# A change to a kernel

A Trainium2 kernel in raw Bass. Each change is traced through the code before it is run; then its result is given, and at the end why.

## The inputs

From the reference program:

~~~python
D_MODEL = 1024
BATCH = 1
SEQ = 512
DEPTH = 1
DEC_BATCH = 8
DEC_SEQ = 4
PAST_LEN = 256
PAGE_SIZE = 128
HEAD_DIM = 64
H_A = 6
H_B = 6
C_GROUPS = 4
C_GROUP_DIM = 64
W_A = H_A * HEAD_DIM
W_B = H_B * HEAD_DIM
W_C = C_GROUPS * C_GROUP_DIM
MIX_WIDTH = W_A + W_B + W_C
IN_WIDTH = 3 * W_A + 3 * W_B + 2 * W_C
MOBA_BLOCK = 256
MOBA_TOPK = 3
MOBA_QBLOCK = 64
SB_QBLOCK = 128
CHUNK = 128
D_FF = 4 * D_MODEL
DEEPNORM_ALPHA = (2 * DEPTH) ** 0.25
DEEPNORM_BETA = (8 * DEPTH) ** -0.25
LN_EPS = 1e-5
kernel_name = 'hymba_moba_stickbreak_gmlp_deepnorm_step'
_drawn_inputs = setup_inputs
def setup_inputs(seed: int = 0) -> dict:
    key = jax.random.key(seed)
    ks = jax.random.split(key, 24)
    n_pages = PAST_LEN // PAGE_SIZE
    n_used = DEC_BATCH * n_pages
    n_pool = n_used + n_used // 4
    f32 = jnp.float32
    nrm = lambda k, shape, s: jax.random.normal(k, shape, f32) * s
    cshape = (DEPTH, n_pool, PAGE_SIZE, H_A, HEAD_DIM)
    cshape_b = (DEPTH, n_pool, PAGE_SIZE, H_B, HEAD_DIM)
    page_table = jax.random.permutation(ks[6], n_pool)[:n_used].astype(jnp.int32).reshape(DEC_BATCH, n_pages)
    w_in = nrm(ks[7], (DEPTH, D_MODEL, IN_WIDTH), D_MODEL ** -0.5)
    col = jnp.arange(IN_WIDTH)
    is_value = ((col >= 2 * W_A) & (col < 3 * W_A)) | ((col >= 3 * W_A + 2 * W_B) & (col < 3 * W_A + 3 * W_B))
    w_in = w_in * jnp.where(is_value, DEEPNORM_BETA, 1.0).astype(f32)
    return {
        'x_prompt': nrm(ks[0], (BATCH, SEQ, D_MODEL), 1.0),
        'x_sample': nrm(ks[1], (DEC_BATCH, DEC_SEQ, D_MODEL), 1.0),
        'cache_k_a': nrm(ks[2], cshape, 1.0),
        'cache_v_a': nrm(ks[3], cshape, 1.0),
        'cache_k_b': nrm(ks[4], cshape_b, 1.0),
        'cache_v_b': nrm(ks[5], cshape_b, 1.0),
        'page_table': page_table,
        'ln_in_g': 1.0 + nrm(ks[8], (D_MODEL,), 0.02),
        'ln_in_b': nrm(ks[9], (D_MODEL,), 0.02),
        'w_in': w_in,
        'w_out': nrm(ks[10], (DEPTH, MIX_WIDTH, D_MODEL), MIX_WIDTH ** -0.5 * DEEPNORM_BETA),
        'w_spatial': nrm(ks[11], (DEPTH, C_GROUPS, CHUNK, CHUNK), CHUNK ** -0.5),
        'b_spatial': 1.0 + nrm(ks[12], (DEPTH, C_GROUPS, CHUNK), 0.1),
        'ln_c_g': 1.0 + nrm(ks[13], (DEPTH, C_GROUPS, C_GROUP_DIM), 0.02),
        'ln_c_b': nrm(ks[14], (DEPTH, C_GROUPS, C_GROUP_DIM), 0.02),
        'ln1_g': 1.0 + nrm(ks[15], (DEPTH, D_MODEL), 0.02),
        'ln1_b': nrm(ks[16], (DEPTH, D_MODEL), 0.02),
        'w_ff1': nrm(ks[17], (DEPTH, D_MODEL, D_FF), D_MODEL ** -0.5 * DEEPNORM_BETA),
        'w_ff2': nrm(ks[18], (DEPTH, D_FF, D_MODEL), D_FF ** -0.5 * DEEPNORM_BETA),
        'ln2_g': 1.0 + nrm(ks[19], (DEPTH, D_MODEL), 0.02),
        'ln2_b': nrm(ks[20], (DEPTH, D_MODEL), 0.02),
    }
def setup_inputs(seed=0):
    import zlib
    import numpy as np
    out = dict(_drawn_inputs(seed))
    spreads = {}
    factors = {'b_spatial': 2.86,
     'ln_c_b': 2.917,
     'ln1_g': 7.824,
     'ln1_b': 7.8,
     'ln2_g': 8.055,
     'ln2_b': 8.361}
    for name, (base, spread) in spreads.items():
        noise = np.random.default_rng([zlib.crc32(name.encode()), seed]).standard_normal(out[name].shape)
        drawn = base * np.exp(spread * noise) if base else spread * noise
        out[name] = __import__('jax').numpy.asarray(drawn.astype(out[name].dtype))
    for name, factor in factors.items():
        out[name] = (out[name] * factor).astype(out[name].dtype)
    return out
~~~

## The kernel

This version passes the check below. Parts that the changes do not touch are left out, as marked.

~~~python
from contextlib import ExitStack
import numpy as np
from concourse import mybir
ALU = mybir.AluOpType
ACT = mybir.ActivationFunctionType
AX_X = mybir.AxisListType.X
F32 = mybir.dt.float32
F32R = mybir.dt.float32r
I32 = mybir.dt.int32
P = 128
D_MODEL = 1024
KT = D_MODEL // P
SEQ = 512
NB = 8
NQ = 4
NS = NB * NQ
T = SEQ + NS
QT = SEQ // P
CUT = NS + 2 * P
WIDE = (T - CUT, CUT)
SAMPLES, PROMPT = slice(0, NS), slice(NS, T)
HD = 64
H = 6
PAIRS = H // 2
W_ATT = H * HD
GROUPS = 4
W_C = GROUPS * HD
# ... lines 28 to 30 left out
CHUNK = 128
# ... lines 32 to 40 left out
SK = PAST + NS
IN_UNITS = 22
OUT_UNITS = D_MODEL // P
FG = 4
# ... lines 45 to 47 left out
STAGE = 2
RING = 4
# ... lines 50 to 55 left out
X_ORDER = (QT, *range(QT))
C_TILE = (2, 3, 0, 1)
Y_ORDER = (0, 1, QT, 2, 3)
def tile_cols(t):
    return SAMPLES if t == QT else slice(NS + P * t, NS + P * (t + 1))
def _pack(*sizes):
    at, out = 0, {}
    for name, cols in sizes:
# ... lines 64 to 66 left out
CONST, CONSTS = _pack(("ident", P), ("below_neg", P), ("upto", P), ("mean", P))
# ... lines 68 to 70 left out
def hybrid_layer(nc, x_prompt, x_sample, weights, cache_k_a, cache_v_a, cache_k_b, cache_v_b,
# ... lines 72 to 83 left out
    rows = [P] * QT + [NS]
    with ExitStack() as ctx:
        def sb(name, shape, dt=F32, to=None):
            return (to or ctx).enter_context(nc.sbuf_tensor(name, shape, dt))
        def sem(name):
            return ctx.enter_context(nc.semaphore(name))
        cst = sb("cst", [P, CONSTS])
        h_hi = sb("h_hi", [P, KT, T], F32R)
        h_lo = sb("h_lo", [P, KT, T], F32R)
        m_hi = sb("m_hi", [P, KT, T], F32R)
        m_lo = sb("m_lo", [P, KT, T], F32R)
        w_raw = sb("w_raw", [P, STAGE, KT * P])
        w_hi = sb("w_hi", [P, RING, KT * P], F32R)
        w_lo = sb("w_lo", [P, RING, KT * P], F32R)
        lnp = sb("lnp", [P, 4, KT])
        eps = sb("eps", [P, 1])
        warm = sb("warm", [P, 1])
        qbd = [sb(f"qbd{y}", [P, NB, PAIRS, 32]) for y in range(2)]
# ... lines 102 to 114 left out
        xin = sb("xin", [P, QT + 1, D_MODEL], to=ph)
        x_n = sb("x_n", [P, KT, T], to=ph)
        dist = sb("dist", [P, SEQ], to=ph)
        x_st = sb("x_st", [P, QT + 1, 12], to=ph)
        x_mv = sb("x_mv", [P, QT + 1, 2], to=ph)
        x_sd = sb("x_sd", [P, QT + 1], to=ph)
        x_rs = sb("x_rs", [P, QT + 1], to=ph)
        x_sh = sb("x_sh", [P, QT + 1], to=ph)
# ... lines 123 to 139 left out
        left = sb("left", [P, 2, SEQ], to=pr)
# ... lines 141 to 144 left out
        q_st = sb("q_st", [P, 2, 2, SEQ], F32R, to=pr)
# ... lines 146 to 153 left out
        wbd = sb("wbd", [NS, GROUPS, NS], to=sa)
# ... lines 155 to 177 left out
        wo_hi = sb("wo_hi", [P, OUT_UNITS - RING, KT * P], F32R, to=wo)
        wo_lo = sb("wo_lo", [P, OUT_UNITS - RING, KT * P], F32R, to=wo)
        wo.close()
        ln2 = sb("ln2", [P, 2, D_MODEL], to=ff)
        y_n = sb("y_n", [P, QT + 1, D_MODEL], to=ff)
# ... lines 183 to 188 left out
        acc = ctx.enter_context(nc.psum_tensor("acc", [P, 4, 512], F32))
        s_bank = [ctx.enter_context(nc.psum_tensor(f"s_bank{j}", [P, 512], F32)) for j in range(2)]
        t_bank = ctx.enter_context(nc.psum_tensor("t_bank", [P, 512], F32))
        o_bank = ctx.enter_context(nc.psum_tensor("o_bank", [P, 512], F32))
        def c_(name, r=P, lo=0, hi=None):
            where, t = (CONST, cst) if name in CONST else (S_CONST, s_cst)
            at, n = where[name]
            if t is s_cst and at < S_ROWS:
                t = s_rows
            elif t is s_cst:
                at -= S_ROWS
            return t[0:r, at + lo:at + (n if hi is None else hi)]
        def ident(r):
            return c_("ident", r, 0, r)
        x_loaded = [sem(f"x_loaded{j}") for j in range(QT + 1)]
        const_loaded, const2_loaded, s_const_loaded = sem("const_loaded"), sem("const2_loaded"), sem("s_const_loaded")
        pages_loaded = sem("pages_loaded")
        x_stat = sem("x_stat")
        x_std = sem("x_std")
# ... lines 208 to 216 stand in the diff
        hi_done, lo_done = sem("hi_done"), sem("lo_done")
        half_done = sem("half_done")
        acc_act, acc_dve = sem("acc_act"), sem("acc_dve")
        z_copied, q_copied = sem("z_copied"), sem("q_copied")
        q_stack_hi, q_stack_lo = sem("q_stack_hi"), sem("q_stack_lo")
        k_stack_hi, k_stack_lo = sem("k_stack_hi"), sem("k_stack_lo")
# ... lines 223 to 270 left out
        y_std = sem("y_std")
        y_rec = sem("y_rec")
        y_copied = sem("y_copied")
        y_pool_scaled, y_pool_done = sem("y_pool_scaled"), sem("y_pool_done")
        y_centred, y_dve_done = sem("y_centred"), sem("y_dve_done")
# ... lines 276 to 284 stand in the diff
            i, s = divmod(n, 8)
            return i, s, s // 2, s % 2, P * (s // 2 + 1)
        OWN = (slice(0, HD), slice(HD, P))
        Q_PARTS = (slice(0, 2 * P), slice(2 * P, SEQ))
        def k_st(i):
            return (m_hi, m_lo)[i % 2][:, 6:8, PROMPT]
        def pt_bank(n):
            return t_bank[:, :] if n % 2 == 0 else acc[:, 2, :]
        def y_banks(o):
            return ((s_bank[0][:, :], s_bank[1][:, :]), (t_bank[:, :], o_bank[:, :]),
                    (acc[:, 2, :], acc[:, 3, :]))[o % 3]
        def last_bank(q):
            return acc[:, q % (4 if q < KT else 2), 0:WIDE[1 - q // KT]]
        TURNS = [(0, 0), (0, 1), (1, 0), (1, 1), (2, 0), (2, 1), (3, 0), (4, 0), (3, 1), (4, 1)]
        def turned(o, j):
            return TURNS.index((o, j)) + 1
# ... lines 301 to 303 left out
        def keys_sem(n):
            return kp_loaded[K_SLOT[n]], 16 * PAGES * (K_SLOT[:n].count(K_SLOT[n]) + 1)
        def values_of(gi, b4, pg):
            if (gi, b4) in V_IN_KEYS:
                return keys_of(V_IN_KEYS[gi, b4])[:, pg].rearrange("p c k -> p (c k)")
            if gi == 1:
                return w_raw[:, b4, W_ATT * pg:W_ATT * (pg + 1)]
# ... lines 311 to 313 left out
        def halves(hf):
            return (slice(CUT, T), slice(0, CUT))[hf]
# ... lines 316 to 326 left out
        OUT_ORDER = [(0, m) for m in range(RING)] + [(1, 0)] + [(0, m) for m in range(RING, KT)] \
# ... lines 328 to 345 left out
        def _(sp):
            at, n = CONST["ident"]
            for t in X_ORDER[:2]:
                sp.dma_start(x_rows_sb(t), x_rows[t]).then_inc(x_loaded[t], 16)
            sp.dma_start(cst[:, at:at + n], consts[:, at:at + n]).then_inc(const_loaded, 16)
            sp.dma_start(lnp[:, :, :], ln_cols).then_inc(const_loaded, 16)
            for t in X_ORDER[2:]:
# ... lines 353 to 385 left out
            for u in range(IN_UNITS + 1, IN_UNITS + RING):
# ... lines 387 to 402 left out
            sp.wait_ge(lo_done, IN_UNITS + RING)
# ... lines 404 to 424 left out
            for u in range(IN_UNITS + RING, FF0):
                load_first(u)
            def segment(kind, par, prev, c):
                for j in range(FG):
                    load_unit(c["unit"] + j, (FF0 + j) % STAGE, c["unit"] + (j - STAGE + 1))
            mlp(sp, segment)
            for j, row in enumerate((ln2_g, ln2_b)):
                sp.dma_start(ln2[:, j, :], row.to_broadcast([P, D_MODEL])).then_inc(ln2_loaded, 16)
            def store(o, j, done, count):
                t = Y_ORDER[o]
                dst = y_prompt[0, P * t:P * (t + 1), :] if t < QT else y_sample.rearrange("b t d -> (b t) d")
                sp.wait_ge(done, count)
                sp.dma_start(dst[:, 512 * j:512 * (j + 1)],
                             y_n[0:rows[t], o, 512 * j:512 * (j + 1)]).then_inc(y_written, 16)
# ... lines 439 to 444 left out
            store(4, 1, y_dve_done, 4)
            sp.wait_ge(y_written, 16 * 2 * (QT + 1))
            for j in range(2):
                sp.wait_ge(kv_out[j], 16 * 6)
            sp.wait_ge(samples_written, 16 * 5)
        @block.gpsimd
        def _(pool):
            def lo_part(slot, stage, u):
                pool.wait_ge(hi_done, u + 1)
                for a in range(0, KT * P, 2 * P):
                    part = slice(a, a + 2 * P)
                    op = pool.tensor_tensor(w_lo[:, slot, part], w_raw[:, stage, part],
                                            w_hi[:, slot, part].bitcast(F32), ALU.subtract)
                op.then_inc(lo_done, 1)
# ... lines 459 to 471 stand in the diff
            for h in range(H):
                pool.tensor_scalar(sid_r[:, h, :], c_("ident"), SLOPES[h], None, ALU.mult).then_inc(bias_ready, 1)
            lo_part(3, 3 % STAGE, 3)
            pool.tensor_copy(id_r[:, :], c_("ident")).then_inc(bias_ready, 1)
            pool.tensor_copy(below_r[:, :], c_("below_neg")).then_inc(bias_ready, 1)
            def keep_samples(i):
                y, p = divmod(i, PAIRS)
                if i == 0:
                    pool.wait_ge(zeroed, 3)
                pool.wait_ge(acc_act, 3 * i + 3)
                pool.wait_ge(acc_dve, 3 * i + 3)
                for h in range(2):
                    r = slice(HD * h, HD * (h + 1))
                    pool.tensor_copy(qbd[y][r, :, p, 8 * p + NQ * h:8 * p + NQ * (h + 1)],
                                     z_q[i % 2][r, SAMPLES].rearrange("d (b q) -> d b q", q=NQ)).then_inc(q_copied, 1)
                    pool.wait_ge(q_copied, 2 * i + h + 1)
                pool.tensor_copy(k_new[y][:, p, :], z_kv[i % 2][:, 0, SAMPLES]).then_inc(z_copied, 1)
            for u in range(4, IN_UNITS + RING):
                lo_part(u % RING, u % STAGE, u)
                if u in (10, 12):
                    pool.wait_ge(s_const_loaded, 32)
                    a = 2 * ((u - 10) // 2)
                    src = c_("s_bias" if a == 0 else "s_neg")
                    pool.tensor_copy(sb_r[:, a:a + 2, :], src.rearrange("p (g k) -> p g k", k=SK)).then_inc(sb_ready, 1)
                if u >= 7 and (u - 7) % 3 == 0 and (u - 7) // 3 < 6:
                    pool.wait_ge(lo_done, u + 1)
# ... lines 498 to 501 left out
            for j, row in enumerate((lnc_g, lnc_b)):
# ... lines 503 to 508 left out
            pool.wait_ge(wbd_zero, 1)
            for b in range(NB):
                pool.dma_start(wbd[NQ * b:NQ * (b + 1), :, NQ * b:NQ * (b + 1)],
                               w_spatial[0:NQ, :, 0:NQ]).then_inc(g_loaded, 16)
            pool.wait_ge(g_loaded, 16 * (3 + GROUPS + NB))
            for g in range(GROUPS):
                pool.tensor_tensor(wsp[:, g, :], wsp[:, g, :], c_("upto"), ALU.mult).then_inc(wsp_ready, 1)
                pool.tensor_tensor(wbd[:, g, :], wbd[:, g, :], c_("s_chunk", NS), ALU.mult).then_inc(wsp_ready, 1)
            for u in range(IN_UNITS + RING, FF0):
                pool.wait_ge(hi_done, u + 1)
                for a in range(0, KT * P, 2 * P):
                    part = slice(a, a + 2 * P)
                    op = pool.tensor_tensor(wo_lo[:, u - IN_UNITS - RING, part], w_raw[:, u % STAGE, part],
                                            wo_hi[:, u - IN_UNITS - RING, part].bitcast(F32), ALU.subtract)
                op.then_inc(lo_done, 1)
            for u in range(FF0, FF0 + RING):
                lo_part(u % RING, u % STAGE, u)
            pool.wait_ge(mean_copied, 2)
            for k in range(DVE_CENTRES, KT):
                pool.tensor_tensor(res[:, k, halves(1)], res[:, k, halves(1)], mean_b[:, halves(1)],
                                   ALU.subtract).then_inc(centred_pool, 1)
            pool.wait_ge(norm1_lo, 2 * KT)
            for k in range(KT):
                pool.tensor_scalar(res[:, k, :], res[:, k, :], lnp[:, 3, k:k + 1], ALPHA, ALU.add,
                                   ALU.mult).then_inc(res_scaled, 1)
            first = [True]
            def segment(kind, par, prev, c):
# ... lines 536 to 538 left out
                for j in range(FG):
                    lo_part((FF0 + j) % RING, (FF0 + j) % STAGE, c["unit"] + j)
            mlp(pool, segment)
            pool.wait_ge(ln2_loaded, 32)
            for n in range(6):
                o, j = n // 2, (1, 0)[n % 2]
                r, cols = rows[Y_ORDER[o]], slice(512 * j, 512 * (j + 1))
                y = y_n[0:r, o, cols]
                pool.wait_ge(y_copied, n + 1)
                pool.tensor_tensor(y, y, ln2[0:r, 0, cols], ALU.mult).then_inc(y_pool_scaled, 1)
                pool.wait_ge(y_pool_scaled, n + 1)
                pool.tensor_tensor(y, y, ln2[0:r, 1, cols], ALU.add).then_inc(y_pool_done, 1)
        @block.scalar
        def _(act):
            def hi_part(slot, stage, u, used, loaded):
                if used is not None:
                    act.wait_ge(half_done, used)
# ... lines 556 to 595 stand in the diff
                if i >= 2 and j == 0:
                    act.wait_ge(z_copied, i - 1)
                    act.wait_ge(q_stack_lo, 8 * (i - 1))
                if i >= 2 and j == 1:
                    act.wait_ge(k_stack_lo, 2 * (i - 1))
                if j == 0:
                    act.activation(z_q[i % 2][:, halves(0)], src, ACT.Copy, scale=SCALE).then_inc(acc_act, 1)
                else:
                    act.activation(z_kv[i % 2][:, j - 1, halves(0)], src, ACT.Copy).then_inc(acc_act, 1)
            def stack_q_hi(i, part):
                cols = Q_PARTS[part]
                act.wait_ge(acc_act, 3 * i + 1)
                act.wait_ge(acc_dve, 3 * i + 1)
                if i:
                    act.wait_ge(s_ready, 8 * (i - 1) + 4 * (part + 1))
                for h in range(2):
                    src = z_q[i % 2][OWN[h], NS + cols.start:NS + cols.stop]
                    for order in range(2):
                        act.activation(q_st[OWN[h ^ order], h, order, cols], src, ACT.Copy).then_inc(q_stack_hi, 1)
            def stack_k_hi(i):
                act.wait_ge(acc_act, 3 * i + 2)
                act.wait_ge(acc_dve, 3 * i + 2)
                for h in range(2):
                    act.activation(k_st(i)[OWN[h], h, :], z_kv[i % 2][OWN[h], 0, PROMPT], ACT.Copy).then_inc(k_stack_hi, 1)
            for u in range(3):
                read_half(u)
                hi_unit(u + RING)
                if u == 0:
                    stack_q_hi(0, 0)
                elif u == 1:
# ... lines 626 to 628 left out
            def probs(n):
# ... lines 630 to 633 left out
                else:
                    act.wait_ge(s_ready, n + 1)
                    act.wait_ge(p_scaled, n - 1)
                    act.activation(keep[:, b, 0:L], s_bank[b][:, 0:L], ACT.Sigmoid, scale=-1.0)
                if n >= 3:
                    act.wait_ge(pt_ready, n - 2)
                if i < PAIRS:
                    act.activation(prob[:, n % 3, 0:L], s_bank[b][:, 0:L], ACT.Exp, bias=nmx[:, b:b + 1],
                                   accum_out=rsum[:, b:b + 1]).then_inc(p_written, 1)
                else:
                    act.activation(prob[:, n % 3, 0:L], s_bank[b][:, 0:L], ACT.Sigmoid).then_inc(p_written, 1)
            def keep_turned(n):
                i, s, t, h, L = item(n)
                act.wait_ge(pt_ready, n + 1)
                act.activation(prob_t[h][:, t * (t + 1) // 2:(t + 1) * (t + 2) // 2, :],
                               pt_bank(n)[:, 0:L].rearrange("p (k q) -> p k q", q=P), ACT.Copy).then_inc(pt_read, 1)
            for n in range(ITEMS + 4):
# ... lines 651 to 653 left out
                if n < ITEMS and s < 2:
# ... lines 655 to 658 left out
                    dst = (k_tok, v_tok)[s][i % 2]
                    act.activation(dst[:, :, :], acc[:, 3, :], ACT.Copy).then_inc(kv_act, 1)
                    act.wait_ge(kv_act, 2 * i + s + 1)
                    act.dma_start(kv_prompt[y][s][:, :, P * p:P * (p + 1)], dst[:, :, :]).then_inc(kv_out[i % 2], 16)
# ... lines 663 to 752 left out
            def squares(hf):
                for k in range(KT):
# ... lines 755 to 760 left out
                    act.activation(sq[:, k, 0:WIDE[hf]], res[:, k, halves(hf)], ACT.Square).then_inc(sq_done, 1)
            def std(hf):
                act.wait_ge(var_ready, hf + 1)
                act.activation(sd_b[:, halves(hf)], (t_bank, o_bank)[hf][:, 0:WIDE[hf]], ACT.Sqrt,
                               bias=eps[:, 0:1]).then_inc(std_done, 1)
            def affine(hf):
                for k in range(KT):
                    act.wait_ge(scaled, KT * hf + k + 1)
                    act.activation(h_hi[:, k, halves(hf)], res[:, k, halves(hf)], ACT.Identity,
                                   bias=lnp[:, 3, k:k + 1]).then_inc(norm1_hi, 1)
# ... lines 771 to 778 left out
            def segment(kind, par, prev, c):
# ... lines 780 to 788 left out
                for j in range(FG):
                    if kind == "up" and prev is not None:
                        act.wait_ge(half_done, (c["tile"] + j) * 2 + 1)
                        act.wait_ge(hid_squared, c["up"] * FG + (j - 3))
                        act.activation(relu[:, j, halves(0)], acc[:, 2 * (j % 2), 0:WIDE[0]],
                                       ACT.Relu).then_inc(acc_act, 1)
# ... lines 795 to 797 left out
                    if isinstance(u, int) and u + RING >= UNITS:
                        continue
                    used = j + 1 + UPS if prev is None else 2 * (j + 1) if kind == "up" else 4 * (j + 1)
                    hi_part((FF0 + j) % RING, (FF0 + j) % STAGE, u + RING, c["tile"] * 2 + used,
                            c["unit"] * (16 // STAGE) + 16 * ((j + RING) // STAGE + 1))
            mlp(act, segment)
            for o in range(QT + 1):
                r = rows[Y_ORDER[o]]
                act.wait_ge(y_aggregated, o + 1)
                act.activation(y_sd[0:r, o:o + 1], y_mv[0:r, o, 1:2], ACT.Sqrt, bias=eps[0:r, 0:1]).then_inc(y_std, 1)
# ... lines 808 to 810 left out
                for j in (1, 0):
                    act.activation(y_n[0:r, o, 512 * j:512 * (j + 1)], y_banks(o)[j][0:r, :], ACT.Identity,
                                   bias=y_sh[0:r, o:o + 1], scale=y_rs[0:r, o:o + 1]).then_inc(y_copied, 1)
        @block.vector
        def _(dve):
            def x_scale(o):
                t = X_ORDER[o]
                r = rows[t]
                dve.wait_ge(x_std, o + 1)
                dve.reciprocal(x_rs[0:r, t:t + 1], x_sd[0:r, t:t + 1]).then_inc(x_factors, 1)
# ... lines 821 to 827 stand in the diff
                    dve.bn_stats(x_st[0:r, t, 6 * j:6 * j + 6],
# ... lines 829 to 860 stand in the diff
                if i >= 2 and j == 0:
                    dve.wait_ge(z_copied, i - 1)
                    dve.wait_ge(q_stack_hi, 8 * (i - 1))
                if i >= 2 and j == 1:
                    dve.wait_ge(k_stack_hi, 2 * (i - 1))
                if j == 0:
                    dve.tensor_scalar(z_q[i % 2][:, halves(1)], src, SCALE, None, ALU.mult).then_inc(acc_dve, 1)
                else:
                    dve.tensor_copy(z_kv[i % 2][:, j - 1, halves(1)], src).then_inc(acc_dve, 1)
            def stack_q_lo(i, part):
                cols = Q_PARTS[part]
                for h in range(2):
                    dve.wait_ge(q_stack_hi, 8 * i + 4 * part + 2 * h + 1)
                    z = z_q[i % 2][OWN[h], NS + cols.start:NS + cols.stop]
                    hi = q_st[OWN[h], h, 0, cols].bitcast(F32)
                    for order in range(2):
                        dve.tensor_tensor(q_st[OWN[1 - (h ^ order)], h, order, cols], z, hi,
                                          ALU.subtract).then_inc(q_stack_lo, 1)
            def stack_k_lo(i):
                for h in range(2):
                    dve.wait_ge(k_stack_hi, 2 * i + h + 1)
                    dve.tensor_tensor(k_st(i)[OWN[1 - h], h, :], z_kv[i % 2][OWN[h], 0, PROMPT],
                                      k_st(i)[OWN[h], h, :].bitcast(F32), ALU.subtract).then_inc(k_stack_lo, 1)
# ... lines 884 to 889 left out
            def row_max(n):
# ... lines 891 to 893 left out
                dve.tensor_reduce(mx[:, b:b + 1], s_bank[b][:, 0:L], AX_X, ALU.max).then_inc(row_maxed, 1)
                dve.wait_ge(row_maxed, n + 1)
                dve.tensor_scalar(nmx[:, b:b + 1], mx[:, b:b + 1], -1.0, None, ALU.mult).then_inc(max_ready, 1)
            def normalise(n):
# ... lines 898 to 902 left out
                dve.tensor_scalar(prob[:, n % 3, 0:L], prob[:, n % 3, 0:L], rinv[:, b:b + 1], None,
                                  ALU.mult).then_inc(p_scaled, 1)
            def stick(n):
# ... lines 906 to 909 left out
                dve.tensor_tensor_scan(left[:, b, 0:L][:, ::-1], back, back, 1.0, ALU.mult,
                                       ALU.min).then_inc(stick_left, 1)
                dve.wait_ge(stick_left, n - 8 * PAIRS + 1)
                dve.tensor_tensor(prob[:, n % 3, 0:L - 1], prob[:, n % 3, 0:L - 1], left[:, b, 1:L],
                                  ALU.mult).then_inc(p_scaled, 1)
            dve.wait_ge(const2_loaded, 32)
            for n in range(ITEMS + 4):
# ... lines 917 to 921 left out
                elif 8 * PAIRS < n <= ITEMS:
                    stick(n - 1)
                if n < ITEMS and s == 2:
                    y, p = divmod(i, PAIRS)
                    dve.wait_ge(kv_turned, 3 * i + 3)
                    dve.tensor_copy(kv_new[y][:, :, P * p:P * (p + 1)],
                                    acc[0:NS, 3, 0:2 * P].rearrange("t (w c) -> t w c", w=2)).then_inc(kv_new_ready, 1)
# ... lines 929 to 947 left out
            def s_max(g):
                dve.wait_ge(s_scores_done, g + 1)
                at = 4 * g
# ... lines 951 to 993 left out
            for gi in range(1, 5):
# ... lines 995 to 1009 left out
                dst = slice(16 * grp, 16 * (grp + 1))
# ... lines 1011 to 1116 left out
            def norm2_centre(o, j):
                cols = slice(512 * j, 512 * (j + 1))
                dve.scalar_tensor_tensor(y_n[:, o, cols], y_banks(o)[j], y_mv[:, o, 0:1], ln2[:, 0, cols],
                                         ALU.subtract, ALU.mult).then_inc(y_centred, 1)
            def norm2_finish(o, j, centred_count):
                cols = slice(512 * j, 512 * (j + 1))
# ... lines 1123 to 1125 left out
            def segment(kind, par, prev, c):
                if kind == "up" and prev is None:
# ... lines 1128 to 1130 left out
                    def relu_second(j):
                        dve.wait_ge(half_done, 2 * c["tile"] + UPS + j + 1)
                        dve.tensor_scalar(relu[:, j, halves(1)], acc[:, 2 * (j % 2) + 1, 0:WIDE[1]], 0.0, None,
                                          ALU.max).then_inc(acc_dve, 1)
# ... lines 1135 to 1137 left out
                    for j in range(UPS):
# ... lines 1139 to 1142 left out
                        dve.wait_ge(acc_dve, c["dve"] + j + 1)
                        up_tile(j, par, halves(1), hid_squared, j + 1, hid_hi_done, j + 1).then_inc(hid_lo_done, 1)
                elif kind == "up":
                    for j in range(UPS):
                        done = c["up"] * FG + (j + 1)
                        dve.wait_ge(half_done, (c["tile"] + j) * 2 + 2)
                        dve.tensor_scalar(relu[:, j, halves(1)], acc[:, 2 * (j % 2) + 1, 0:WIDE[1]], 0.0, None,
                                          ALU.max).then_inc(acc_dve, 1)
                        dve.wait_ge(acc_act, c["act"] + (j + 1))
                        dve.wait_ge(acc_dve, c["dve"] + (j + 1))
                        up_tile(j, par, slice(0, T), hid_squared, done, hid_hi_done, done).then_inc(hid_lo_done, 1)
                elif kind == "down":
                    for m in range(DOWNS):
                        for hf in range(2):
                            dve.wait_ge(half_done, (c["tile"] + m) * 2 + (hf + 1))
                            if m == 0 and hf == 0:
                                dve.wait_ge(res_scaled, KT)
                            dve.tensor_tensor(res[:, m, halves(hf)], res[:, m, halves(hf)],
                                              acc[:, 2 * (m % 2) + hf, 0:WIDE[hf]], ALU.add).then_inc(acc_dve, 1)
                else:
                    for q in range(2 * DOWNS):
                        hf, m = 1 - q // DOWNS, q % DOWNS
                        dve.wait_ge(half_done, c["tile"] * 2 + q + 1)
                        dve.tensor_tensor(res[:, m, halves(hf)], res[:, m, halves(hf)],
                                          last_bank(q), ALU.add).then_inc(acc_dve, 1)
                        if q >= DOWNS:
# ... lines 1169 to 1175 left out
                            elif step == 0:
# ... lines 1177 to 1193 left out
            dve.wait_ge(y_aggregated, 5)
            norm2_centre(4, 0)
            norm2_scale(4)
            norm2_centre(4, 1)
            dve.wait_ge(y_rec, 8)
            norm2_finish(4, 0, 3)
# ... lines 1200 to 1224 stand in the diff
                    w = (wh, wh, wl)[pas]
                    x = (hi, lo, hi)[pas]
                    last = k == len(ks) - 1 and pas == 2
                    mm = pe.matmul(out, w[:, slot, cols(k)], x[:, ks[k], halves(hf)],
                                   start=(k == 0 and pas == 0), stop=last)
                    if last:
                        mm.then_inc(half_done, 1)
            def cols(k):
                return slice(P * k, P * (k + 1))
            def in_unit(u, c):
                if c == 0:
                    pe.wait_ge(lo_done, u + 1)
                    if u:
                        pe.wait_ge(acc_act, u)
                if c == 4 and u:
                    pe.wait_ge(acc_dve, u)
# ... lines 1241 to 1255 stand in the diff
                b = n % 2
                if n >= 2:
                    pe.wait_ge(p_written, n - 1)
                if s == 0:
                    pe.wait_ge(k_stack_hi, 2 * (i + 1))
# ... lines 1261 to 1264 left out
                out = s_bank[b]
                q = q_st[:, h, :, P * t:P * (t + 1)]
                k = k_st(i)[:, h, 0:L]
                if i < PAIRS:
                    pe.matmul(out[:, 0:L], sid_r[:, 2 * i + h, :], dist_r[:, SEQ - L:SEQ], start=True, stop=False)
# ... lines 1270 to 1275 left out
            def turn_probs(n):
# ... lines 1277 to 1280 left out
                for kb in range(t + 1):
                    mm = pe.transpose(pt_bank(n)[:, P * kb:P * (kb + 1)], prob[:, n % 3, P * kb:P * (kb + 1)], ident(P))
                mm.then_inc(pt_ready, 1)
            def values(n):
# ... lines 1285 to 1290 left out
                for kb in range(t + 1):
                    for hh in range(2):
                        r = slice(HD * hh, HD * (hh + 1))
                        mm = pe.matmul(o_bank[r, P * t:P * (t + 1)], v_tok[i % 2][:, kb, r],
                                       prob_t[hh][:, t * (t + 1) // 2 + kb, :], start=(kb == 0), stop=(kb == t))
                mm.then_inc(o_ready, 1)
            def turn_kv(i, s):
                src = z_kv[i % 2]
                if s == 0:
                    pe.wait_ge(acc_act, 3 * i + 3)
                    pe.wait_ge(acc_dve, 3 * i + 3)
# ... lines 1302 to 1305 left out
                if s < 2:
                    for t in range(QT):
                        mm = pe.transpose(acc[:, 3, P * t:P * (t + 1)], src[:, s, tile_cols(t)], ident(P))
                else:
                    for w in range(2):
                        mm = pe.transpose(acc[0:NS, 3, P * w:P * (w + 1)], src[:, w, SAMPLES], ident(P))
                mm.then_inc(kv_turned, 1)
            fill = [(u, c) for u in range(3, IN_UNITS) for c in range(8)]
            for n in range(ITEMS + 4):
                i, s = divmod(n, 8)
                if n < ITEMS:
                    if s == 0:
                        pe.wait_ge(acc_act, 3 * i + 2)
                        pe.wait_ge(acc_dve, 3 * i + 2)
                    scores(n)
                for uc in fill[3 * n:3 * n + 1]:
                    in_unit(*uc)
# ... lines 1323 to 1355 left out
            for t in range(QT):
                for ct in range(2):
                    mm = pe.transpose(acc[:, t // 2, W_C * (t % 2) + P * ct:W_C * (t % 2) + P * (ct + 1)],
                                      z_c[:, 2 + ct, tile_cols(t)], ident(P))
            mm.then_inc(vt_ready, 1)
            def s_scores(gi):
# ... lines 1362 to 1370 left out
                for new in range(2):
                    for p in range(PAIRS):
                        for b4 in range(4):
                            out = t_bank[32 * b4:32 * (b4 + 1), slice(PAST, SK) if new else slice(0, PAST)]
                            keys = k_new[y][:, p, :] if new else keys_of(4 * gi + b4)[:, :, p, :]
                            mm = pe.matmul(out, qbd[y][:, 4 * grp + b4, p, :], keys, start=False,
# ... lines 1377 to 1387 left out
            def s_values(g):
# ... lines 1389 to 1392 left out
                for pg in range(PAGES + 1):
                    for b4 in range(4):
# ... lines 1395 to 1400 left out
                        else:
                            mm = pe.matmul(s_bank[0][r, 0:W_ATT], s_pt[0:NS, 2, r], kv_new[y][:, 1, :], start=False,
                                           stop=True, tile_position=(0, 32 * b4))
                mm.then_inc(s_values_done, 1)
            def s_pick(g):
# ... lines 1406 to 1410 left out
                for p in range(PAIRS):
                    mm = pe.matmul(s_bank[1][:, 16 * p:16 * (p + 1)], s_own[:, P * p:P * (p + 1)], c_("s_pick"),
                                   start=True, stop=True)
                mm.then_inc(s_picked, 1)
            def mix_rows():
                pe.wait_ge(v_steps, 8)
                pe.wait_ge(wsp_ready, 2 * GROUPS)
                for j in range(2):
                    for ch in range(QT):
                        for g2 in range(2):
                            g = 2 * j + g2
                            mm = pe.matmul(acc[HD * g2:HD * (g2 + 1), j, CHUNK * ch:CHUNK * (ch + 1)],
                                           vt[:, ch, HD * g:HD * (g + 1)], wsp[:, g, :], start=True, stop=True)
                    mm.then_inc(mix_ready, 1)
            def mix_samples():
                pe.wait_ge(s_lo_done, 3)
                for j in range(2):
                    for g2 in range(2):
                        g = 2 * j + g2
                        mm = pe.matmul(s_bank[1][HD * g2:HD * (g2 + 1), 64 + NS * j:64 + NS * (j + 1)],
# ... lines 1431 to 1434 left out
            for ct in range(2):
                mm = pe.transpose(acc[0:NS, 0, P * ct:P * (ct + 1)], z_c[:, 2 + ct, SAMPLES], ident(P))
# ... lines 1437 to 1541 left out
            def turn_stream(o, j, ms=range(4)):
                t = Y_ORDER[o]
                for m in ms:
                    mm = pe.transpose(y_banks(o)[j][0:rows[t], P * m:P * (m + 1)],
# ... lines 1546 to 1555 left out
def constants():
    c = np.zeros((P, CONSTS + SEQ), np.float32)
    s = np.zeros((P, S_CONSTS), np.float32)
    def put(name, a):
        to, where = (c, CONST) if name in CONST else (s, S_CONST)
        at, n = where[name]
# ... lines 1562 to 1575 left out
    for grp in range(2):
        at = np.arange(grp * SK, (grp + 1) * SK)
        own = (new >= 0) & (new // NQ == 4 * grp + b)
# ... lines 1579 to 1588 left out
def split_units(w_in, w_out, w_ff1, w_ff2):
    def columns(w, at, n=P):
# ... lines 1591 to 1599 left out
    def down(g):
        rows = w_ff2[P * FG * g:P * FG * (g + 1)]
# ... lines 1602 to 1646 left out
~~~

## The check

Each version is built for the chip and then run in the instruction-level simulator with its race detector on. The run must end, and the outputs must be finite and agree with the reference within bounds. A version can fail by a data race, a semaphore race, a deadlock, NaN or inf, wrong values, a read of memory that it has not written, or a refusal by the build. The simulator fills memory that was never written with NaN and refuses most reads of bytes that still belong to an earlier tile.

## Change 1, to the kernel above

~~~diff
--- before.py
+++ after.py
@@ -208,9 +208,9 @@
         x_factors = sem("x_factors")
         x_norm, x_norm_dve = sem("x_norm"), sem("x_norm_dve")
         xt_ready = sem("xt_ready")
-        xn_even, xn_odd = sem("xn_even"), sem("xn_odd")
-        hi_even, hi_odd = sem("hi_even"), sem("hi_odd")
-        h_even, h_odd = sem("h_even"), sem("h_odd")
+        xn_dve, xn_act = sem("xn_dve"), sem("xn_act")
+        x_hi, x_lo = sem("x_hi"), sem("x_lo")
+        w0_lo = sem("w0_lo")
         zeroed = sem("zeroed")
         bias_ready, sb_ready = sem("bias_ready"), sem("sb_ready")
         w_loaded = [sem(f"w_loaded{j}") for j in range(STAGE)]
@@ -276,9 +276,12 @@
         y_written = sem("y_written")
         def x_rows_sb(t):
             return xin[0:rows[t], t, :]
-        def xt_banks(k):
-            a, b = ((acc[:, 2, :], acc[:, 3, :]), (t_bank[:, :], o_bank[:, :]))[k % 2]
-            return a[:, 0:SEQ], b[:, 0:NS]
+        def x_step(q):
+            hf, k = 1 - q // KT, q % KT
+            bank = (s_bank[0], s_bank[1], t_bank, o_bank)[q % 4]
+            return hf, k, bank[:, 0:WIDE[hf]], q % 4 == 3
+        def first_bank(u, hf):
+            return acc[:, 2 * (u % 2) + hf if u < 2 else hf, 0:WIDE[hf]]
         def out_bank(q):
             return acc[:, (q + 2) % 4, 0:WIDE[OUT_ORDER[q][0]]]
         def item(n):
@@ -459,13 +462,14 @@
             pool.memset(eps[:, :], EPS).then_inc(zeroed, 1)
             for y in range(2):
                 pool.memset(qbd[y][:, :, :, :], 0.0).then_inc(zeroed, 1)
-            lo_part(0, 0, 0)
-            for k in range(0, KT, 2):
-                pool.wait_ge(hi_even, k // 2 + 1)
-                pool.tensor_tensor(h_lo[:, k, :], x_n[:, k, :], h_hi[:, k, :].bitcast(F32),
-                                   ALU.subtract).then_inc(h_even, 1)
-                if k == 0:
-                    lo_part(1, 1 % STAGE, 1)
+            pool.wait_ge(w_loaded[0], 16)
+            pool.tensor_copy(w_hi[:, 0, :], w_raw[:, 0, :]).then_inc(hi_done, 1)
+            pool.wait_ge(hi_done, 1)
+            for a in range(4):
+                part = slice(2 * P * a, 2 * P * (a + 1))
+                pool.tensor_tensor(w_lo[:, 0, part], w_raw[:, 0, part], w_hi[:, 0, part].bitcast(F32),
+                                   ALU.subtract).then_inc(w0_lo if a < 3 else lo_done, 1)
+            lo_part(1, 1, 1)
             lo_part(2, 2 % STAGE, 2)
             pool.wait_ge(const2_loaded, 32)
             pool.tensor_copy(dist_r[:, :], dist[:, :]).then_inc(bias_ready, 1)
@@ -556,40 +560,50 @@
                 act.wait_ge(w_loaded[stage], loaded)
                 act.activation(w_hi[:, slot, :], w_raw[:, stage, :], ACT.Copy).then_inc(hi_done, 1)
             def hi_unit(u):
-                hi_part(u % RING, u % STAGE, u, 2 * (u - RING + 1) if u >= RING else None, 16 * (u // STAGE + 1))
+                hi_part(u % RING, u % STAGE, u, max(3, 2 * (u - RING + 1)), 16 * (u // STAGE + 1))
             act.wait_ge(zeroed, 1)
             act.activation(warm[:, :], eps[:, :], ACT.Sqrt)
-            for o in range(QT + 2):
-                if o <= QT:
-                    t = X_ORDER[o]
-                    r = rows[t]
-                    act.wait_ge(x_stat, 3 * (o + 1))
-                    act.activation(x_sd[0:r, t:t + 1], x_mv[0:r, t, 1:2], ACT.Sqrt,
-                                   bias=eps[0:r, 0:1]).then_inc(x_std, 1)
-                if o == QT + 1:
-                    hi_unit(0)
-                elif o:
-                    t = X_ORDER[o - 1]
-                    r = rows[t]
-                    act.wait_ge(x_factors, 2 * o)
-                    act.activation(xin[0:r, t, :], xin[0:r, t, :], ACT.Identity, bias=x_sh[0:r, t:t + 1],
-                                   scale=x_rs[0:r, t:t + 1]).then_inc(x_norm, 1)
+            def x_std_step(o):
+                t = X_ORDER[o]
+                r = rows[t]
+                act.wait_ge(x_stat, 3 * (o + 1))
+                act.activation(x_sd[0:r, t:t + 1], x_mv[0:r, t, 1:2], ACT.Sqrt,
+                               bias=eps[0:r, 0:1]).then_inc(x_std, 1)
+            def x_normal(o, cols):
+                t = X_ORDER[o]
+                r = rows[t]
+                act.wait_ge(x_factors, 2 * (o + 1))
+                act.activation(xin[0:r, t, cols], xin[0:r, t, cols], ACT.Identity, bias=x_sh[0:r, t:t + 1],
+                               scale=x_rs[0:r, t:t + 1]).then_inc(x_norm, 1)
+            def x_high(q):
+                hf, k, bank, own = x_step(q)
+                act.wait_ge(xt_ready, q + 1)
+                act.activation(h_hi[:, k, halves(hf)], bank, ACT.Identity, bias=lnp[:, 1, k:k + 1],
+                               scale=lnp[:, 0, k:k + 1]).then_inc(x_hi, 1)
+                if own:
+                    act.activation(x_n[:, k, halves(hf)], bank, ACT.Identity, bias=lnp[:, 1, k:k + 1],
+                                   scale=lnp[:, 0, k:k + 1]).then_inc(xn_act, 1)
+            for o in range(2):
+                x_std_step(o)
+                x_normal(o, slice(0, D_MODEL))
+            x_std_step(2)
+            x_normal(2, slice(0, D_MODEL // 2))
+            x_normal(2, slice(D_MODEL // 2, D_MODEL))
+            x_std_step(3)
             act.wait_ge(const_loaded, 32)
-            for k in range(1, KT, 2):
-                act.wait_ge(xt_ready, k + 1)
-                for dst, src in zip((PROMPT, SAMPLES), xt_banks(k)):
-                    act.activation(x_n[:, k, dst], src, ACT.Identity, bias=lnp[:, 1, k:k + 1],
-                                   scale=lnp[:, 0, k:k + 1]).then_inc(xn_odd, 1)
-                act.wait_ge(xn_odd, k + 1)
-                act.activation(h_hi[:, k, :], x_n[:, k, :], ACT.Copy).then_inc(hi_odd, 1)
-                if k == 1:
-                    hi_unit(1)
-            hi_unit(2)
-            hi_unit(3)
+            for q in range(2 * KT):
+                x_high(q)
+                if q == 1:
+                    x_normal(3, slice(0, D_MODEL))
+                if q in (3, 9, 13):
+                    hi_part((1, 2, 3)[(3, 9, 13).index(q)], (1, 0, 1)[(3, 9, 13).index(q)],
+                            (1, 2, 3)[(3, 9, 13).index(q)], None, (16, 32, 32)[(3, 9, 13).index(q)])
+                if q == 4:
+                    x_std_step(4)
             def read_half(u):
                 i, j = divmod(u, 3)
-                act.wait_ge(half_done, 2 * u + 1)
-                src = acc[:, 0, 0:WIDE[0]]
+                act.wait_ge(half_done, 2 * u + 1 if u >= 3 else (3, 4, 6)[u])
+                src = acc[:, 0, 0:WIDE[0]] if u >= 3 else first_bank(u, 0)
                 if u >= 18:
                     act.activation(z_c[:, C_TILE[u - 18], halves(0)], src, ACT.Copy).then_inc(acc_act, 1)
                     return
@@ -821,7 +835,8 @@
                 dve.wait_ge(x_factors, 2 * o + 1)
                 dve.scalar_tensor_tensor(x_sh[0:r, t:t + 1], x_mv[0:r, t, 0:1], -1.0, x_rs[0:r, t:t + 1],
                                          ALU.mult, ALU.mult).then_inc(x_factors, 1)
-            for o, t in enumerate(X_ORDER):
+            def x_stats(o):
+                t = X_ORDER[o]
                 r = rows[t]
                 dve.wait_ge(x_loaded[t], 16)
                 for j in range(2):
@@ -829,32 +844,44 @@
                                  xin[0:r, t, 512 * j:512 * (j + 1)]).then_inc(x_stat, 1)
                 dve.wait_ge(x_stat, 3 * o + 2)
                 dve.bn_aggr(x_mv[0:r, t, :], x_st[0:r, t, :]).then_inc(x_stat, 1)
-                if o:
-                    x_scale(o - 1)
-            x_scale(QT)
-            dve.wait_ge(x_factors, 2 * (QT + 1))
-            t = X_ORDER[QT]
-            dve.tensor_scalar(xin[:, t, :], xin[:, t, :], x_rs[:, t:t + 1], x_sh[:, t:t + 1], ALU.mult,
-                              ALU.add).then_inc(x_norm_dve, 1)
+            def x_value(q):
+                hf, k, bank, other = x_step(q)
+                if not other:
+                    dve.wait_ge(xt_ready, q + 1)
+                    dve.tensor_scalar(x_n[:, k, halves(hf)], bank, lnp[:, 0, k:k + 1], lnp[:, 1, k:k + 1],
+                                      ALU.mult, ALU.add).then_inc(xn_dve, 1)
+            def x_rest(q):
+                hf, k, bank, other = x_step(q)
+                dve.wait_ge(x_hi, q + 1)
+                if other:
+                    dve.wait_ge(xn_act, q // 4 + 1)
+                else:
+                    dve.wait_ge(xn_dve, q - q // 4 + 1)
+                dve.tensor_tensor(h_lo[:, k, halves(hf)], x_n[:, k, halves(hf)],
+                                  h_hi[:, k, halves(hf)].bitcast(F32), ALU.subtract).then_inc(x_lo, 1)
+            for o in range(3):
+                x_stats(o)
+                x_scale(o)
+            x_stats(3)
             dve.wait_ge(const_loaded, 32)
-            def x_odd(k):
-                dve.wait_ge(hi_odd, (k + 1) // 2)
-                dve.tensor_tensor(h_lo[:, k, :], x_n[:, k, :], h_hi[:, k, :].bitcast(F32),
-                                  ALU.subtract).then_inc(h_odd, 1)
-            for k in range(0, KT, 2):
-                dve.wait_ge(xt_ready, k + 1)
-                for dst, src in zip((PROMPT, SAMPLES), xt_banks(k)):
-                    dve.tensor_scalar(x_n[:, k, dst], src, lnp[:, 0, k:k + 1], lnp[:, 1, k:k + 1],
-                                      ALU.mult, ALU.add).then_inc(xn_even, 1)
-                dve.wait_ge(xn_even, k + 2)
-                dve.tensor_copy(h_hi[:, k, :], x_n[:, k, :]).then_inc(hi_even, 1)
-                if k >= 2:
-                    x_odd(k - 1)
-            x_odd(KT - 1)
+            x_value(0)
+            x_scale(3)
+            for q in range(2 * KT):
+                if q + 1 < 2 * KT:
+                    x_value(q + 1)
+                x_rest(q)
+                if q == 4:
+                    x_stats(4)
+                if q == 5:
+                    x_scale(4)
+                    dve.wait_ge(x_factors, 2 * (QT + 1))
+                    t = X_ORDER[QT]
+                    dve.tensor_scalar(xin[:, t, :], xin[:, t, :], x_rs[:, t:t + 1], x_sh[:, t:t + 1], ALU.mult,
+                                      ALU.add).then_inc(x_norm_dve, 1)
             def read_half(u):
                 i, j = divmod(u, 3)
-                dve.wait_ge(half_done, 2 * u + 2)
-                src = acc[:, 1, 0:WIDE[1]]
+                dve.wait_ge(half_done, 2 * u + 2 if u >= 3 else (1, 2, 5)[u])
+                src = acc[:, 1, 0:WIDE[1]] if u >= 3 else first_bank(u, 1)
                 if u >= 18:
                     dve.tensor_copy(z_c[:, C_TILE[u - 18], halves(1)], src).then_inc(acc_dve, 1)
                     return
@@ -1200,25 +1227,25 @@
             norm2_finish(4, 1, 4)
         @block.tensor
         def _(pe):
-            def turn_x(k, ts=range(QT + 1)):
-                if k >= 2:
-                    pe.wait_ge((xn_even, xn_odd)[k % 2], 2 * (k // 2))
-                main, rest = xt_banks(k)
-                for t in ts:
-                    if k == 0:
-                        pe.wait_ge(*((x_norm, X_ORDER.index(t) + 1) if t != X_ORDER[-1] else (x_norm_dve, 1)))
-                    if t < QT:
-                        pe.transpose(main[:, P * t:P * (t + 1)], xin[:, t, P * k:P * (k + 1)], ident(P))
-                    else:
-                        pe.transpose(rest, xin[0:NS, QT, P * k:P * (k + 1)], ident(NS)).then_inc(xt_ready, 1)
+            def spin(count):
+                zeros = qbd[0][:, :, :, :].rearrange("p b c q -> p (b c q)")
+                for _ in range(count):
+                    pe.matmul(acc[:, 0, :], zeros[:, 0:P], zeros[:, 0:SEQ], start=True, stop=True)
+            def turn_x(q, t):
+                hf, k, bank, _ = x_step(q)
+                at = 0 if t == QT else NS + P * t if t < 2 else P * (t - 2)
+                mm = pe.transpose(bank[:, at:at + rows[t]], xin[0:rows[t], t, P * k:P * (k + 1)], ident(rows[t]))
+                if t in (1, 3):
+                    mm.then_inc(xt_ready, 1)
+            pe.wait_ge(zeroed, 2)
+            spin(4)
             pe.wait_ge(const_loaded, 32)
-            for t in range(QT - 1):
-                for k in range(2):
-                    turn_x(k, (t,))
-            for k in range(2):
-                turn_x(k, (QT - 1, QT))
-            for k in range(2, 6):
-                turn_x(k)
+            for o, t in enumerate((QT, 0, 1)):
+                pe.wait_ge(x_norm, o + 1)
+                for q in range(4):
+                    turn_x(q, t)
+                if o == 1:
+                    spin(1)
             def product(wh, wl, slot, cols, hi, lo, ks, out, hf, part=slice(None)):
                 work = [(k, pas) for k in range(len(ks)) for pas in range(3)]
                 for k, pas in work[part]:
@@ -1241,15 +1268,42 @@
                 hf = c // 4
                 product(w_hi, w_lo, u % RING, cols, h_hi, h_lo, range(KT), acc[:, hf, 0:WIDE[hf]], hf,
                         slice(6 * (c % 4), 6 * (c % 4 + 1)))
-            for u in range(3):
-                for c in range(8):
-                    if u == 0 and c < 4:
-                        pe.wait_ge(h_even, c + 1)
-                        pe.wait_ge(h_odd, c + 1)
-                    in_unit(u, c)
-                    if u == 0 and c == 0:
-                        turn_x(6)
-                        turn_x(7)
+            def first_unit(u, q):
+                hf, k, _, _ = x_step(q)
+                product(w_hi, w_lo, u, cols, h_hi, h_lo, range(KT), first_bank(u, hf), hf, slice(3 * k, 3 * k + 3))
+            def turn_next(q):
+                if q == 4:
+                    pe.wait_ge(x_norm, 4)
+                if q == KT:
+                    pe.wait_ge(x_norm, 5)
+                    pe.wait_ge(x_norm_dve, 1)
+                for t in (QT, 0, 1) if q < KT else (2, 3):
+                    turn_x(q, t)
+            for q in range(KT):
+                pe.wait_ge(x_lo, q + 1)
+                if q % 2 == 0:
+                    pe.wait_ge(*((w0_lo, q // 2 + 1) if q < 6 else (lo_done, 1)))
+                first_unit(0, q)
+                turn_next(q + 4)
+                if q == 4:
+                    pe.wait_ge(lo_done, 2)
+                if q >= 4:
+                    first_unit(1, q - 4)
+            for q in range(4, KT):
+                first_unit(1, q)
+                pe.wait_ge(x_lo, KT + q - 3)
+                turn_next(q + 8)
+            for q in range(KT, 2 * KT):
+                pe.wait_ge(x_lo, q + 1)
+                first_unit(0, q)
+                first_unit(1, q)
+            pe.wait_ge(lo_done, 3)
+            pe.wait_ge(acc_dve, 1)
+            for q in range(KT):
+                first_unit(2, q)
+            pe.wait_ge(acc_act, 1)
+            for q in range(KT, 2 * KT):
+                first_unit(2, q)
             pe.wait_ge(bias_ready, H + 3)
             def scores(n):
                 i, s, t, h, L = item(n)
~~~

### Trace

1. The hunks in order.
- Semaphores: `xn_even/odd`, `hi_even/odd` and `h_even/odd` give way to `xn_dve`, `xn_act`, `x_hi`, `x_lo` and `w0_lo`.
- Helpers: `x_step(q)` rotates `s_bank[0]`, `s_bank[1]`, `t_bank`, `o_bank`. `first_bank(u, hf)` puts unit 0 in acc banks 0/1, unit 1 in 2/3 and unit 2 in 0/1.
- Pool: unit 0's `w_hi` copy moves here with `hi_done`. Its four low parts increment `w0_lo` three times, then `lo_done`.
- Scalar: normalisation is reordered, `x_high` writes `h_hi` (and `x_n` for q%4==3), `hi_part` for units 1 to 3 comes after q = 3, 9, 13, and `hi_unit` and `read_half` counts change.
- Vector: `x_stats`, `x_value`, `x_rest`, and `read_half` counts (1, 2, 5).
- Tensor: `spin`, split `turn_x`, and interleaved `first_unit` for units 0 to 2.

2. Shapes. CUT = 32+256 = 288, T = 544, WIDE = (256, 288). For q<8, hf = 1 and tiles QT, 0, 1 land at 0, 32, 160, ending at 288. For q>=8, tiles 2 and 3 land at 0 and 128, ending at 256. These match `halves(hf)`, and only t = 1 or 3 increments `xt_ready`. All three pieces are therefore in PSUM at count q+1, as MATMULs complete in program order.

3. Is `xin` normalised before each transpose? `x_norm` goes 1, 2, 3 and 4 (two halves of tile 1), then 5 (tile 2). The opening loop waits 1, 2, 3, and q 0..3 use columns 0..511, which is the first half. q = 4 waits 4. q = 8 waits 5 and `x_norm_dve` 1. These waits cover every read.

4. Reuse of the rotating banks. Turn 4 refills bank 0 after `x_lo >= 1`; `x_rest(0)` waited `x_hi` 1 and `xn_dve` 1, so both readers are finished. Turn 8 follows `x_lo >= 5`. Turns 12..15 follow `x_lo` 9..12. For q = 3 the difference waits `xn_act` 1. For q = 4 the DVE count is 4-1+1 = 4, and q = 4 is the fourth value that engine writes. Writer against reader is ordered.

5. Readers of one bank. For q = 0, `x_high(0)` and `x_value(0)` wait only for `xt_ready` 1, then read `s_bank[0]` from ScalarE and VectorE with nothing between. The Trainium skill's PSUM page says read against read on one bank and quadrant is also a collision. The removed code kept each `xt_banks(k)` pair to one engine. Two engines reading one bank is new on twelve of sixteen steps; whether the simulator's detector counts two reads is not shown.

6. Product counts. `slice(3*k, 3*k+3)` is the three passes of one k, start on k = 0, last on k = 7. `half_done` comes as unit 0 hf1 = 1, unit 1 hf1 = 2, unit 0 hf0 = 3, unit 1 hf0 = 4, unit 2 hf1 = 5, unit 2 hf0 = 6. ACT waits (3, 4, 6) and DVE (1, 2, 5), which agree. Interleaved groups use different banks, so no start flag clears another group's bits.

7. Bank and slot reuse. Unit 2 hf1 rewrites acc 1 after `acc_dve` 1, and hf0 rewrites acc 0 after `acc_act` 1. Unit 3 waits for 3 of each. `hi_unit(4)` waits max(3, 2) = 3, the last read of slot 0; units 5 and 6 wait 4 and 6. Scores write `s_bank` after PE passed `x_lo` 16. None of these overlap.

8. `spin`: qbd[0] has 8*3*32 = 768 columns, `zeros[:, 0:512]` fits and fills one bank. `zeroed` 2 covers eps and qbd[0], incremented by Pool in that order. Unit 0 hf0 later starts with start=True over acc 0. Operands are fp32 SBUF, output PSUM: legal.

9. Could the crossing waits lock? ACT at q = 1 needs `x_factors` 8; DVE's `x_scale(3)` needs `x_std` 4, issued before ACT's loop. ACT at q = 4 needs `x_stat` 15; `x_stats(4)` follows `x_value(5)`, whose turn PE issues at its q = 1. PE at q = 4 needs `x_norm_dve`, from DVE's q = 5, which needs turn 6 (PE's q = 2) and `x_hi` 6, after ACT's `x_std_step(4)`. No cycle.

10. `hi_done` now has two incrementing engines. Pool runs `pool.tensor_copy(w_hi[:, 0, :], ...).then_inc(hi_done, 1)` and then `pool.wait_ge(hi_done, 1)`. ACT's `hi_part(1, 1, 1, None, 16)` after `x_high(3)` also increments `hi_done`. Is ACT's increment held until Pool's has landed, or until Pool's wait has passed?

11. ACT's chain to that increment: `used` is None, so no `half_done` wait; `w_loaded[1] >= 16`; `xt_ready >= 4`. The latter needs `zeroed` 2, `const_loaded` 32 and `x_norm` 3. `x_norm` needs `x_factors` from DVE, fed by `x_loaded`, `x_stat`, `x_std`. PE's opening turns precede its first `w0_lo` wait. `x_lo`, `w0_lo` and `lo_done` are not in this chain. Pool's only contribution is the memsets, which come before its copy. The loader lines for `w_loaded` are partly left out, but unit 1 goes to stage 1, which is empty.

12. So if `w_loaded[0]` is late, ACT may bring `hi_done` to 1 while Pool's copy runs. `pool.wait_ge(hi_done, 1)` can then be met by the wrong increment, and the subtraction reads `w_hi[:, 0, part]` without its proof of completion. Even when the copy wins in time, ACT's increment is unordered with the wait. Before the change only ACT incremented `hi_done` for all units, so its counts named units.

13. Other waits on it: `lo_part(1, 1, 1)` waits 2, which needs both increments, because unit 2's follows `x_high(9)`. That needs turn 9, after PE's `w0_lo` waits. That one is sound; only the wait for 1 is ambiguous. `lo_done` keeps a single incrementing engine.

14. Arithmetic: `h_hi` is rounded from ACT's value and `h_lo` takes `x_n - h_hi`, so a rounding difference between engines is absorbed. Any later readers of `x_n` would be in left-out lines.

15. Weighing. Data ordering, counts and progress hold in the printed lines. Two exposures remain: paired PSUM reads, whose detection is uncertain, and the `hi_done` wait for 1 that two unordered increments can meet, which is a semaphore race by the check's wording. The forecast is a semaphore race at Pool's wait for `hi_done` 1, with doubt over whether the detector sees it when Pool is early.

Verdict before the run: it fails with a semaphore race (chance of passing: 33 in 100).

### Result

The version failed with a data race.

~~~text
PsumBankConflict: PSUM bank conflict (core 0): Activation READ(s_bank0) and the earlier DVE READ(s_bank0) both use PSUM bank 4, partitions 0-31, and nothing orders them: the earlier instruction is DVE instruction #19 and engine Activation is only synchronized with DVE instructions through #18.
Prior Instruction I-2244 : DVE TensorScalarPtr wait:S[xt_ready]>=1 out=[dt.float32@x_n_set:[[4352, 128], [1, 288]]] in=[dt.float32@s_bank0_set:[[512, 128], [1, 288]], dt.float32@lnp_set:[[32, 128], [1, 1]], dt.float32@lnp_set+8:[[32, 128], [1, 1]]] op0=AluOpType.mult reverse0=False op1=AluOpType.add reverse1=False apply_transpose=False is_tensor_scalar_addr=False is_scalar_tensor_tensor=False is_tensor_tensor_scan=False negate_second_output=False  update:S[xn_dve]++1
Current Instruction I-1116 : ACT Activation wait:S[xt_ready]>=1 out=[dt.float32r@h_hi_set:[[4352, 128], [1, 288]]] in=[dt.float32@s_bank0_set:[[512, 128], [1, 288]], dt.float32@lnp_set+8:[[32, 128], [1, 1]], dt.float32@lnp_set:[[32, 128], [1, 1]], 0] func=ActivationFunctionType.Identity  update:S[x_hi]++1
~~~

## Trying a fix

Step 5 found it: I-2244 is `x_value(0)` and I-1116 `x_high(0)`, both waiting only for `xt_ready` 1 before reading bank 4. A repair must order every such pair or keep each bank's reads to one engine. Steps 10 and 12 found a second fault, the unordered `hi_done` increments, also mended here.

~~~diff
--- before.py
+++ after.py
@@ -579,4 +579,6 @@
                 hf, k, bank, own = x_step(q)
                 act.wait_ge(xt_ready, q + 1)
+                if not own:
+                    act.wait_ge(xn_dve, q - q // 4 + 1)
                 act.activation(h_hi[:, k, halves(hf)], bank, ACT.Identity, bias=lnp[:, 1, k:k + 1],
                                scale=lnp[:, 0, k:k + 1]).then_inc(x_hi, 1)
@@ -597,4 +599,5 @@
                     x_normal(3, slice(0, D_MODEL))
                 if q in (3, 9, 13):
+                    act.wait_ge(hi_done, 1)
                     hi_part((1, 2, 3)[(3, 9, 13).index(q)], (1, 0, 1)[(3, 9, 13).index(q)],
                             (1, 2, 3)[(3, 9, 13).index(q)], None, (16, 32, 32)[(3, 9, 13).index(q)])
~~~

ScalarE now reads each of the twelve shared banks after VectorE's read. VectorE issues `x_value(q)` before `x_rest(q - 1)`, which needs only `x_hi` q, so no cycle forms. ScalarE's first `hi_done` increment now follows Pool's, whose copy needs only the memsets and `w_loaded[0]`. The remaining risk is the left-out loader lines and later readers, or a further fault that the bank conflict hid. Chance of passing: 77 in 100.

The patched version passed the check.

The pass bears out that ordering the two reads removes the reported conflict. The patch cures it and gives up the overlap of the paired bank reads; nothing was run on a chip. The `hi_done` wait was not tested alone. "each of the twelve shared banks" should be three banks over twelve steps, and "needs only `x_hi` q" omits `x_rest`'s own wait for `xn_dve` or `xn_act`.

## Why change 1 failed

The deciding rule is on the Trainium skill's PSUM page: two engines may not use one bank and quadrant together, reads included. Before change 1, each `xt_banks(k)` pair was read by one engine alone, so no wait between readers was needed.

On a chip, overlapping reads raise `PSUM_COLLISION`, and the readers mostly get wrong data. Chip not run.

The trace in hindsight. Step 5 found the exact pair, counted twelve of sixteen steps and cited the right rule, then left open "whether the simulator's detector counts two reads". Step 15 therefore ranked `hi_done` first. The skill page includes reads against reads, so this pair deserved the first rank; the message confirms that the detector counts them. The two reads at q = 0 are unordered on any schedule. Reading wrong data through `hi_done` needed a late `w_loaded[0]`.

The `hi_done` suspicion agrees with the printed lines, but no run shows it. ACT's increment was ordered neither after Pool's wait for 1 nor after the increment which that wait counts. Either order would do. The patched version supplies the second: ACT waits for `hi_done` 1 before its own first increment.

To carry over. When a change lets a second engine access a PSUM bank and quadrant that another engine accesses, be it only to read, treat the two accesses as a bank conflict unless something orders them. A shared wait for the same ready semaphore does not order them.
